# A change to a kernel

A Trainium2 kernel in raw Bass. Each change is traced through the code before it is run; then its result is given, and at the end why.

## The inputs

From the reference program:

~~~python
D_MODEL = 1024
BATCH = 1
SEQ = 1024
DEPTH = 2
N_META = 16
N_A_LAYERS = DEPTH // 2
N_B_LAYERS = DEPTH - N_A_LAYERS
SSM_GROUP = 16
SSM_GROUPS = D_MODEL // SSM_GROUP
SSM_STATE = 64
DT_MIN = 1e-3
DT_MAX = 1e-1
HEAD_DIM = 64
N_Q_HEADS = D_MODEL // HEAD_DIM
N_KV_HEADS = 4
GQA_GROUP = N_Q_HEADS // N_KV_HEADS
KV_DIM = N_KV_HEADS * HEAD_DIM
WINDOW = 128
BLOCK = 128
PAD_FRONT = BLOCK - N_META
NEG = -1e30
N_EXPERT_GROUPS = 4
EXPERTS_PER_GROUP = 8
N_EXPERTS = N_EXPERT_GROUPS * EXPERTS_PER_GROUP
TOP_K = 2
D_EXPERT = D_MODEL // 2
MOE_BLOCK = 128
RMS_EPS = 1e-6
kernel_name = 'yoco_s5_swa_sink_hier_moe'
F32 = jnp.float32
_drawn_inputs = setup_inputs
def setup_inputs(seed: int = 0) -> dict:
    key = jax.random.key(seed)
    ks = iter(jax.random.split(key, 40))
    nrm = lambda shape, s: jax.random.normal(next(ks), shape, F32) * s
    G, P, C = SSM_GROUPS, SSM_STATE, SSM_GROUP
    a_im0 = jnp.pi * jnp.arange(P, dtype=F32)
    return {
        'x': nrm((BATCH, SEQ, D_MODEL), 1.0),
        'meta_tokens': nrm((N_META, D_MODEL), 1.0),
        'norm_mix': 1.0 + nrm((DEPTH, D_MODEL), 0.02),
        'norm_ffn': 1.0 + nrm((DEPTH, D_MODEL), 0.02),
        'norm_kv': 1.0 + nrm((D_MODEL,), 0.02),
        'norm_final': 1.0 + nrm((D_MODEL,), 0.02),
        'ssm_a_re': -0.5 * jnp.exp(nrm((N_A_LAYERS, G, P), 0.05)),
        'ssm_a_im': a_im0 + nrm((N_A_LAYERS, G, P), 0.01),
        'ssm_log_dt': jax.random.uniform(next(ks), (N_A_LAYERS, G), F32,
                                         minval=math.log(DT_MIN), maxval=math.log(DT_MAX)),
        'ssm_b_re': nrm((N_A_LAYERS, G, P, C), (2 * C) ** -0.5),
        'ssm_b_im': nrm((N_A_LAYERS, G, P, C), (2 * C) ** -0.5),
        'ssm_c_re': nrm((N_A_LAYERS, G, C, P), P ** -0.5),
        'ssm_c_im': nrm((N_A_LAYERS, G, C, P), P ** -0.5),
        'ssm_d': nrm((N_A_LAYERS, D_MODEL), 1.0),
        'ssm_w_glu': nrm((N_A_LAYERS, D_MODEL, 2 * D_MODEL), D_MODEL ** -0.5),
        'w_kv': nrm((D_MODEL, 2 * KV_DIM), D_MODEL ** -0.5),
        'b_kv': nrm((2 * KV_DIM,), 0.01),
        'w_q': nrm((N_B_LAYERS, D_MODEL, D_MODEL), D_MODEL ** -0.5),
        'b_q': nrm((N_B_LAYERS, D_MODEL), 0.01),
        'attn_sinks': nrm((N_B_LAYERS, N_Q_HEADS), 1.0),
        'w_o': nrm((N_B_LAYERS, D_MODEL, D_MODEL), D_MODEL ** -0.5),
        'b_o': nrm((N_B_LAYERS, D_MODEL), 0.01),
        'moe_w_grp': nrm((DEPTH, D_MODEL, N_EXPERT_GROUPS), D_MODEL ** -0.5),
        'moe_b_grp': nrm((DEPTH, N_EXPERT_GROUPS), 0.01),
        'moe_w_exp': nrm((DEPTH, D_MODEL, N_EXPERTS), D_MODEL ** -0.5),
        'moe_b_exp': nrm((DEPTH, N_EXPERTS), 0.01),
        'moe_w_gate': nrm((DEPTH, N_EXPERTS, D_MODEL, D_EXPERT), D_MODEL ** -0.5),
        'moe_w_up': nrm((DEPTH, N_EXPERTS, D_MODEL, D_EXPERT), D_MODEL ** -0.5),
        'moe_w_down': nrm((DEPTH, N_EXPERTS, D_EXPERT, D_MODEL), D_EXPERT ** -0.5),
    }
def setup_inputs(seed=0):
    import zlib
    import numpy as np
    out = dict(_drawn_inputs(seed))
    spreads = {}
    factors = {'norm_kv': 3.253,
     'norm_final': 7.325,
     'ssm_a_re': 39.04,
     'b_q': 6.917,
     'attn_sinks': 5.462,
     'b_kv': 6.367,
     'b_o': 5.643}
    for name, (base, spread) in spreads.items():
        noise = np.random.default_rng([zlib.crc32(name.encode()), seed]).standard_normal(out[name].shape)
        drawn = base * np.exp(spread * noise) if base else spread * noise
        out[name] = __import__('jax').numpy.asarray(drawn.astype(out[name].dtype))
    for name, factor in factors.items():
        out[name] = (out[name] * factor).astype(out[name].dtype)
    return out
~~~

## The kernel

This version passes the check below. Parts that the changes do not touch are left out, as marked.

~~~python
import math
from contextlib import ExitStack
import numpy as np
import concourse.bass as bass
from concourse import mybir
F32 = mybir.dt.float32
F32R = mybir.dt.float32r
F16 = mybir.dt.float16
I32 = mybir.dt.int32
U32 = mybir.dt.uint32
ALU = mybir.AluOpType
ACT = mybir.ActivationFunctionType
AX = mybir.AxisListType
D = 1024
SEQ = 1024
N_META = 16
T_ALL = SEQ + N_META
P = 128
DC = D // P
XT = SEQ // P
EPS = 1e-6
G = 64
C = 16
S = 64
# ... lines 25 to 47 left out
def tile_rows(i):
    return P if i < XT else N_META
def semaphore_source(nc, ctx, prefix):
# ... lines 51 to 54 left out
    def sem(name):
        sems.append(nc.alloc_semaphore(name=prefix + name))
        return sems[-1]
# ... lines 58 to 60 left out
    half = DC // W_KV
# ... lines 62 to 68 left out
def phase_mixer(nc, t):
    NT = XT + 1
# ... lines 71 to 78 left out
    NQ = 4
    QW = D // NQ
    BANKS = 6
    RW = G * NCH
# ... lines 83 to 86 left out
    with ExitStack() as ctx:
        def sb(name, shape, dt=F32):
            return ctx.enter_context(nc.sbuf_tensor("mix_" + name, shape, dt))
# ... lines 90 to 94 left out
        sem = semaphore_source(nc, ctx, "mix_")
# ... lines 96 to 129 left out
        z_cb = s1[:, Z0 + 8 * NCH:Z0 + 8 * NCH + D].rearrange("p (s g c) -> p s g c", s=L, c=C)
        z_hi, z_lo = (over(f"z_{x}", [P, CB, SEQ], at, F32R) for x, at in (("hi", r4_at), ("lo", r3_at)))
        HALF = 4 * RW // 2
        w_hi = [over(f"w_hi{b}", [P, DC, 2 * QW], at, F32R) for b, at in enumerate((r2_at, r1_at + HALF))]
        w_lo = [over(f"w_lo{b}", [P, DC, 2 * QW], at, F32R) for b, at in enumerate((r2_at + HALF, s1_at))]
        rot_at, rot_w = region("rot", 4 * J * BLK)
        rot = rot_w[:, :].rearrange("p (o a k) -> p o a k", o=2, k=BLK)
        xm = rot_w[0:N_META, 0:D]
        sig, val = (rot_w[:, q * 2 * QW:(q + 1) * 2 * QW].rearrange("p (b m) -> p b m", b=2) for q in range(2))
# ... lines 139 to 143 left out
        lam_w = sb("lam", [P, D])
# ... lines 145 to 151 left out
        mhalf = sb("mhalf", [P, 1])
        ptiny = sb("ptiny", [1, 1])
        ss = sb("ss", [P, NT])
        rstd = sb("rstd", [P, NT])
        zm = sb("zm", [P, 2, G])
        pick = zm[0:2, :, :].rearrange("p n g -> p (n g)")
# ... lines 158 to 163 stand in the diff
        psr = ctx.enter_context(nc.psum_tensor("mix_psr", [P, 4, 512], F32))
        x_in = [sem(f"x_in{q}") for q in range(L)]
        h_out = [sem(f"h_out{b}") for b in range(HB)]
        w_in = [sem(f"w_in{b}") for b in range(2)]
        lam_in, gd_in, xm_in, b_in, c_in, xm_out, xm2_in, tm_in, h_in, zm_out, zm_in, gain_in = (
            sem(x) for x in ("lam_in", "gd_in", "xm_in", "b_in", "c_in", "xm_out", "xm2_in", "tm_in", "h_in",
                             "zm_out", "zm_in", "gain_in"))
        ident_step, consts_set, pads_set, pool_step, dve_step = (
            sem(x) for x in ("ident_step", "consts_set", "pads_set", "pool_step", "dve_step"))
# ... lines 173 to 175 left out
        gd_copied, trig_done, squares_done, c_copied, uc_done, h_copied, vt_done, st_in, carry_set = (
            sem(x) for x in ("gd_copied", "trig_done", "squares_done", "c_copied", "uc_done", "h_copied", "vt_done",
# ... lines 178 to 181 left out
        angle_ready, rstd_done, xn_done, bbar_done, dd_done, ca_done, ucm_done, v_done, carries_done, corr_done = (
            sem(x) for x in ("angle_ready", "rstd_done", "xn_done", "bbar_done", "dd_done", "ca_done", "ucm_done",
# ... lines 184 to 189 stand in the diff
            sem(x) for x in ("z_lo_done", "zm_lo_done", "w_lo_done", "val_done", "h_done"))
        def h_groups(q):
            g0 = 8 * (q // 2) + q % 2
            return slice(g0, g0 + 7, 2)
# ... lines 194 to 198 left out
        block = ctx.enter_context(nc.Block())
        @block.sync
        def _(sp):
            for q, src in enumerate((t["ssm_a_re"][0], t["ssm_a_im"][0])):
                sp.dma_start(l_raw[:, q, :], src.rearrange("(j r) p -> j (r p)", r=2)).then_inc(lam_in, 16)
            sp.dma_start(ldt, t["ssm_log_dt"][0].rearrange("(j r) -> j r", r=2)).then_inc(lam_in, 16)
            for x, src in enumerate((t["norm_mix"][0], t["ssm_d"][0])):
# ... lines 206 to 209 left out
            for q in range(L):
                sp.dma_start(xs[:, q, :], t["x"][0].rearrange("(n s) d -> s n d", s=L)[L - 1 - q]).then_inc(x_in[q], 16)
                if q == 3:
                    for x, src in enumerate((t["ssm_b_re"][0], t["ssm_b_im"][0])):
# ... lines 214 to 218 left out
            sp.wait_ge(xn_done, 1)
            sp.dma_start(xm_dram, xm).then_inc(xm_out, 16)
            sp.wait_ge(xm_out, 16)
            sp.wait_ge(xn_done, NT)
# ... lines 223 to 255 left out
            sp.dma_start(t["gain"][:, :], t["norm_ffn"][0].partition_broadcast(P)).then_inc(gain_in, 16)
            sp.wait_ge(gain_in, 16)
        @block.gpsimd
        def _(pool):
            nc.gpsimd.memset(mhalf[:], -0.5).then_inc(consts_set, 1)
            nc.gpsimd.memset(halfpi[:], math.pi / 2).then_inc(consts_set, 1)
# ... lines 262 to 271 left out
            pool.wait_ge(consts_set, 2)
            for k, (squares, rows, cols) in enumerate(((1, N_META, slice(XT, NT)), (5, P, slice(0, 4)), (9, P, slice(4, XT)))):
                pool.wait_ge(squares_done, squares)
                nc.gpsimd.tensor_scalar(ss[0:rows, cols], ss[0:rows, cols], 1.0 / D, EPS,
                                        ALU.mult, ALU.add).then_inc(pool_step, 1)
                pool.wait_ge(pool_step, k + 1)
                nc.gpsimd.tensor_tensor(rstd[0:rows, cols], ss[0:rows, cols],
                                        mhalf[0:rows, :].to_broadcast([rows, cols.stop - cols.start]),
                                        ALU.pow).then_inc(rstd_done, 1)
# ... lines 281 to 287 left out
        def _(act):
            def norm_inputs(first):
                act.wait_ge(rstd_done, 2 + first // 4)
                for q in range(first, first + 4):
                    nc.scalar.mul(xt[:, :, q, :], xs[:, q, :].rearrange("p (g c) -> p g c", c=C), rstd[:, q:q + 1]
                                  ).then_inc(xn_done, 1)
# ... lines 294 to 296 left out
            nc.scalar.activation(xm_sq, xm, ACT.Square, accum_out=ss[0:N_META, XT:NT]).then_inc(squares_done, 1)
            for q in range(L):
                if q == 4:
                    act.wait_ge(consts_set, 2)
# ... lines 301 to 304 left out
                    act.wait_ge(rstd_done, 1)
                    nc.scalar.mul(xm, xm, rstd[0:N_META, XT:NT]).then_inc(xn_done, 1)
                    norm_inputs(0)
                act.wait_ge(x_in[q], 16)
                nc.scalar.activation(sq[:, q], xs[:, q, :], ACT.Square,
                                     accum_out=ss[:, q:q + 1]).then_inc(squares_done, 1)
            act.wait_ge(squares_done, NT)
# ... lines 312 to 359 left out
            for u in range(NU + 2):
# ... lines 361 to 380 left out
                                       "p (g s c) -> p g s c", g=4, s=L)).then_inc(zcb_done, 1)
                if u in (NU - 3, NU - 1):
# ... lines 383 to 388 stand in the diff
                        split_w(q + 1, half)
                if q == 0:
                    act.wait_ge(zm_in, 32)
                    nc.scalar.copy(z_meta[:, :, 0:N_META], zmr[:].rearrange("p b n s -> p b (n s)")).then_inc(zm_hi_done, 1)
                for i in range(NT):
                    k, n = q * NT + i, tile_rows(i)
                    if i == XT - 1:
                        act.wait_ge(meta_mm, q + 1)
                        nc.scalar.copy(m_hi[:, :], acc(q * NT + XT)[0:MR, :]).then_inc(m_hi_done, 1)
                    act.wait_ge(acc_done, k + 1)
# ... lines 399 to 404 stand in the diff
            def link(ins):
                ins.then_inc(dve_step, 1)
                steps[0] += 1
                dve.wait_ge(dve_step, steps[0])
# ... lines 409 to 423 left out
            def cmul(o_r, o_i, a_r, a_i, b_r, b_i, m):
                tm_ = tmp[:, 0:m * J].rearrange("p (k j) -> p k j", j=J)
                br, bi = (b.unsqueeze(1).to_broadcast([P, m, J]) for b in (b_r, b_i))
# ... lines 427 to 434 left out
            V.tensor_copy(l_raw[:, 2, :].rearrange("p (r s) -> p r s", r=2),
                          ldt.unsqueeze(2).to_broadcast([J, 2, S])).then_inc(ldt_spread, 1)
# ... lines 437 to 470 left out
            dve.wait_ge(squares_done, 1)
# ... lines 472 to 501 left out
            for e in range(4):
                powers_of(e, bb_re, bb_im, v_re, v_im, 1, L - 1, 1, v_done)
                if e == 2:
                    dve.wait_ge(xm_t, 1)
                    dve.wait_ge(squares_done, NT)
# ... lines 507 to 582 left out
            for q in range(NQ):
# ... lines 584 to 586 left out
                for i in range(NT):
# ... lines 588 to 593 left out
                    if k >= 2:
                        dve.wait_ge(h_done, k - 1)
# ... lines 596 to 599 left out
                    V.tensor_tensor(hq, hq, val[0:n, k % 2, :], ALU.add).then_inc(h_done, 1)
        @block.tensor
        def _(pe):
            T = nc.tensor
            rows = [slice(r * S, (r + 1) * S) for r in range(2)]
            pe.wait_ge(ident_step, 2)
# ... lines 606 to 615 left out
            pe.wait_ge(xn_done, NT)
# ... lines 617 to 773 left out
DH = 64
# ... lines 775 to 789 left out
def projections(nc, t, sb, sem, ident, mhalf, ss, rstd, ps_x, acc):
    NT = XT + 1
# ... lines 792 to 811 left out
    gain_in, bias_in, bo_in, bo_added, k_copied = (
        sem("prj_" + x) for x in ("gain_in", "bias_in", "bo_in", "bo_added", "k_copied"))
    h_new, squares_done, ss_scaled, rstd_done, xn_done, xt_mm, xt_hi, xt_lo = (
        sem("prj_" + x) for x in ("h_new", "squares_done", "ss_scaled", "rstd_done", "xn_done", "xt_mm", "xt_hi",
# ... lines 816 to 832 left out
    def project_sp(sp):
# ... lines 834 to 839 left out
        sp.wait_ge(squares_done, NT)
# ... lines 841 to 851 left out
    def project_pool(pool):
        G_ = nc.gpsimd
        for j, i in enumerate(TILE_ORDER):
            n = tile_rows(i)
            pool.wait_ge(squares_done, j + 1)
            G_.tensor_scalar(ss[0:n, i:i + 1], ss[0:n, i:i + 1], 1.0 / D, EPS, ALU.mult, ALU.add).then_inc(ss_scaled, 1)
            pool.wait_ge(ss_scaled, j + 1)
            G_.tensor_tensor(rstd[0:n, i:i + 1], ss[0:n, i:i + 1], mhalf[0:n, :], ALU.pow).then_inc(rstd_done, 1)
        pool.wait_ge(gain_in, 16)
        pool.wait_ge(bo_in, 16)
        pool.wait_ge(xn_done, NT)
        for n in range(Q0, NC):
# ... lines 864 to 867 left out
            G_.tensor_tensor(h[:, i, :], h[:, i, :], sq[:, :], ALU.add).then_inc(bo_added, 1)
        pool.wait_ge(bo_added, XT)
    def project_act(act):
        A = nc.scalar
        A.dma_start(bv[:, :], t["b_kv"][KV:].partition_broadcast(P)).then_inc(bias_in, 16)
# ... lines 873 to 876 left out
        A.dma_start(g_q[:, :], t["norm_mix"][1].rearrange("(p c) -> p c", c=DC)).then_inc(gain_in, 16)
        def squares(j):
            i, n = TILE_ORDER[j], tile_rows(TILE_ORDER[j])
            act.wait_ge(h_new, 2 * (j + 1))
            if j:
                act.wait_ge(squares_done, j)
            A.activation(sq[0:n, :], h[0:n, i, :], ACT.Square, accum_out=ss[0:n, i:i + 1]).then_inc(squares_done, 1)
        def hi_part(j):
            act.wait_ge(xt_mm, j + 1)
            A.copy(split(x_hi, TILE_ORDER[j]), turned(j)).then_inc(xt_hi, 1)
        def normalize(j):
            i, n = TILE_ORDER[j], tile_rows(TILE_ORDER[j])
            act.wait_ge(rstd_done, j + 1)
            if j >= 2:
                act.wait_ge(xt_mm, j - 1)
            A.activation(xn[0:n, j % 2, :], h[0:n, i, :], ACT.Copy, scale=rstd[0:n, i:i + 1]).then_inc(xn_done, 1)
# ... lines 893 to 898 left out
        for n in range(Q0, NC):
            act.wait_ge(gained, n - Q0 + 1)
            A.copy(w_hi[:, n % W_KV], w_raw[:, n % W_KV]).then_inc(w_hi_done, 1)
    def project_dve(dve):
        V = nc.vector
# ... lines 904 to 918 left out
        def store(k):
# ... lines 920 to 924 left out
            elif n < Q0:
# ... lines 926 to 931 left out
                for r in range(2):
                    rows = slice(r * DH, (r + 1) * DH)
# ... lines 934 to 956 left out
    def project_pe(pe):
        T = nc.tensor
        def turn(j):
            i, n = TILE_ORDER[j], tile_rows(TILE_ORDER[j])
            pe.wait_ge(xn_done, j + 1)
# ... lines 962 to 996 left out
def phase_moe(nc, t, layer, out=None):
    NT = XT + 1 if layer == 0 else XT
    last_layer = out is not None
# ... lines 1000 to 1007 left out
    NB = 6
# ... lines 1009 to 1013 left out
    with ExitStack() as ctx:
        def sb(name, shape, dt=F32):
            return ctx.enter_context(nc.sbuf_tensor(f"moe{layer}_{name}", shape, dt))
        def ps(name, banks):
            return ctx.enter_context(nc.psum_tensor(f"moe{layer}_{name}", [P, banks * 512], F32))
        sem = semaphore_source(nc, ctx, f"moe{layer}_")
# ... lines 1020 to 1022 left out
        mhalf = sb("mhalf", [P, 1])
        ss = sb("ss", [P, NT])
        rstd = sb("rstd", [P, NT])
        ps_g, ps_u, ps_ht, ps_m = ps("ps_g", 1), ps("ps_u", 1), ps("ps_ht", 1), ps("ps_m", 1)
        ps_y, ps_xt = ps("ps_y", 2), ps("ps_xt", 2)
        if not last_layer:
            project_sp, project_pool, project_act, project_dve, project_pe = projections(
                nc, t, sb, sem, ident, mhalf, ss, rstd, (ps_xt, ps_y), (ps_g, ps_u, ps_ht, ps_m))
# ... lines 1031 to 1067 left out
        after = sb("after", [1, XTR, N_EXP])
# ... lines 1069 to 1078 left out
        xg = sb("xg", [P, D])
# ... lines 1080 to 1084 left out
        y = sb("y", [P, D])
        ps_r = (ps_xt, ps_y)
        by_tile = ps_ht[:, 0:(NT + 1) * N_EXP].rearrange("p (e i) -> p i e", e=N_EXP)
# ... lines 1088 to 1095 stand in the diff
            sem(x) for x in ("xt_mm_r", "xt_cp_r", "lg_mm", "lg_biased", "lg_done", "exp_ready", "exp_done",
                             "dve_step", "mask_ready", "zero_set", "pfx_mm"))
        iotas_set, tiles_done, oh_done, slot_mm, rows_ready, list_ready = (
# ... lines 1099 to 1105 left out
        if last_layer:
            yc_in = [sem(f"yc_in{b}") for b in range(NB)]
        wkv_in, gained, wkv_hi, wkv_lo = (sem(x) for x in ("wkv_in", "gained", "wkv_hi", "wkv_lo"))
        y_free, h_new, fin_sq, fin_rstd, fin_done, out_done = (
# ... lines 1110 to 1115 stand in the diff
        def rows(i):
            return tile_rows(i)
        def lg_buffer(i):
            return i % 3 if i < XT else 3
        block = ctx.enter_context(nc.Block())
        @block.sync
        def _(sp):
            def load(k, expert):
                if k < 4:
                    src = (w_gate, w_up)[k // 2][expert][:, KC * (k % 2):KC * (k % 2 + 1), :]
                else:
                    src = w_down[expert][:, FW * (k - 4):FW * (k - 3), :]
                sp.dma_start(raw[:, k, :].rearrange("p (c f) -> p c f", c=KC if k < 4 else FW),
                             src).then_inc(raw_in[k], 16)
            sp.wait_ge(rt_zeroed, 2)
            sp.dma_start(w_rt[:, :, 0:N_GRP],
                         t["moe_w_grp"][layer].rearrange("(p c) n -> p c n", c=DC)).then_inc(rt_in, 16)
            sp.dma_start(w_rt[:, :, N_GRP:N_LG],
                         t["moe_w_exp"][layer].rearrange("(p c) n -> p c n", c=DC)).then_inc(rt_in, 16)
            sp.dma_start(b_rt[0:N_GRP, :], t["moe_b_grp"][layer].rearrange("(n o) -> n o", o=1),
# ... lines 1136 to 1146 stand in the diff
            sp.wait_ge(list_ready, 2)
            n_q = sp.value_load(n_more[0:1, 0:1], min_val=0, max_val=XTR) + N_EXP
            def load_of(k, tile, number):
                expert = sp.value_load(tile_exp[0:1, bass.ds(tile, 1)], min_val=0, max_val=N_EXP - 1)
                for i, kk in enumerate(k):
                    sp.wait_ge(lo_done, number + (i - NB + 1))
# ... lines 1153 to 1170 left out
            if last_layer:
                sp.dma_start(gain[:, :], t["norm_final"].partition_broadcast(P)).then_inc(gain_in, 16)
# ... lines 1173 to 1180 left out
            for i in range(NT if last_layer else 0):
                if i >= NB:
                    sp.wait_ge(h_new, 2 * (i - NB + 1))
                sp.dma_start(yc[0:rows(i), i % NB],
                             y_dram[2 * i * P:2 * (i * P + rows(i)), :].rearrange("(p k) d -> p k d", k=2)
                             ).then_inc(yc_in[i % NB], 16)
# ... lines 1187 to 1194 left out
        def _(pool):
            G_ = nc.gpsimd
            G_.memset(y[:, 0:1], 0.0).then_inc(y_free, 1)
            G_.memset(mhalf[:], -0.5).then_inc(consts_set, 1)
            make_identity(nc, pool, ident, ident_step)
            G_.memset(ones[:], 1.0).then_inc(consts_set, 1)
            pool.wait_ge(consts_set, 2)
            G_.affine_select(out=tri[:], in_=ones[:], compare_op=ALU.is_gt, fill=0.0, base=0,
                             pattern=[[1, P]], channel_multiplier=-1).then_inc(consts_set, 1)
            n_pool = [0]
            def link(ins):
                ins.then_inc(pool_step, 1)
                n_pool[0] += 1
                pool.wait_ge(pool_step, n_pool[0])
            def iota(dst, pattern, base, mult):
                n = int(np.prod([c for _, c in pattern]))
                link(G_.iota(iota_i[:, 0:n], pattern=pattern, base=base, channel_multiplier=mult))
                link(G_.tensor_copy(dst, iota_i[:, 0:n]))
            def constants(step):
# ... lines 1214 to 1219 left out
                elif step == 3:
                    iota(iota_t[:, :], [[1, TILES]], 0, 0)
                    link(G_.memset(rst[:], 1.0))
                    link(G_.memset(rst[:, :, 0:1], 0.0))
# ... lines 1224 to 1226 left out
                elif step == 5:
                    if NT > XT:
                        for k in range(2):
                            c = code[:, k, XT:NT]
                            link(G_.affine_select(out=c, in_=c, compare_op=ALU.is_gt, fill=0.0, base=N_META,
                                                  pattern=[[0, 1]], channel_multiplier=-1))
# ... lines 1233 to 1243 stand in the diff
            pool.wait_ge(iotas_set, 1)
            def column(dst, idx, tile, step):
                pool.wait_ge(rows_ready, 1)
                G_.tensor_copy(dst[:, :], idx[:, bass.ds(tile, 1)]).then_inc(ix_step, 1)
                pool.wait_ge(ix_step, step)
                G_.tensor_tensor(unit[:, 0:1], mhalf[:, :], mhalf[:, :], ALU.mult)
            last_x, last_y = pool.to_reg(ROWS - 1), pool.to_reg(2 * ROWS - 1)
            def gather(index):
                G_.indirect_dma_start(xg[:, :], None, xn_dram[:, :],
                                      bass.IndirectOffsetOnAxis(index.bitcast(U32), 0),
                                      bounds_check=last_x, oob_is_err=False).then_inc(xg_in, 16)
            def scatter(tile, step):
                column(si, idx_out, tile, step)
                G_.indirect_dma_start(y_dram[:, :], bass.IndirectOffsetOnAxis(si[:, :].bitcast(U32), 0),
                                      y[:, :], None,
                                      bounds_check=last_y, oob_is_err=False).then_inc(y_out, 16)
                pool.wait_ge(y_out, tile * 16 + 16)
                G_.tensor_tensor(unit[:, 1:2], mhalf[:, :], mhalf[:, :], ALU.mult).then_inc(y_free, 1)
            pool.wait_ge(rows_ready, 1)
            gather(idx_in[:, 0:1])
            pool.wait_ge(list_ready, 2)
            n_q = pool.value_load(n_more[0:1, 0:1], min_val=0, max_val=XTR) + N_EXP
            for tile in range(1, 3):
# ... lines 1267 to 1278 left out
            if last_layer:
                for i in range(NT):
                    pool.wait_ge(fin_sq, i + 1)
                    s_i, r_i = ss[:, i:i + 1], rstd[:, i:i + 1]
                    link(G_.tensor_scalar(s_i, s_i, 1.0 / D, EPS, ALU.mult, ALU.add))
                    G_.tensor_tensor(r_i, s_i, mhalf[:, :], ALU.pow).then_inc(fin_rstd, 1)
            else:
                project_pool(pool)
# ... lines 1287 to 1302 stand in the diff
                n = rows(i)
                A.copy(xt_r[:, i % 2, :, 0:n],
                       ps_r[i % 2].rearrange("p (c m) -> p c m", c=DC)[:, :, 0:n]).then_inc(xt_cp_r, 1)
                if i in EARLY:
                    k = EARLY.index(i)
                    act.wait_ge(raw_in[k], 16)
                    A.copy(hi[:, first_pieces(k) % 3, :], raw[:, k, :]).then_inc(hi_done, 3 if k == 0 else 1)
            act.wait_ge(exp_ready, 1)
            A.activation(eg[:, :, :], eg[:, :, :], ACT.Exp).then_inc(exp_done, 1)
            act.wait_ge(exp_ready, 2)
            A.activation(col["e2"][:, :], col["e2"][:, :], ACT.Exp).then_inc(exp_done, 1)
            act.wait_ge(list_ready, 2)
            n_q = act.value_load(n_more[0:1, 0:1], min_val=0, max_val=XTR) + N_EXP
            def split_hi(number, k, loads):
                act.wait_ge(raw_in[k], loads)
                act.wait_ge(w_used, number - 2)
                A.copy(hi[:, slot(number, k), :], raw[:, k, :]).then_inc(hi_done, 1)
            def slot(number, k):
                return number % 3 if isinstance(number, int) else k % 3
            def x_hi_part(e):
                act.wait_ge(xt_mm, e + 1)
                A.copy(x_hi[:, :, :].rearrange("p c m -> p (c m)"), ps_xt[:, :]).then_inc(xt_hi, 1)
            def silu_of(e):
                act.wait_ge(w_used, 4 if isinstance(e, int) and e == 0 else e * 6 + 2)
                A.activation(silu[:, :], ps_g[:, :], ACT.Silu).then_inc(silu_done, 1)
            def hidden_hi_part(e):
                act.wait_ge(ht_mm, e + 1)
                A.copy(h_hi[:, :, :].rearrange("p c m -> p (c m)"), ps_ht[:, :]).then_inc(ht_hi, 1)
            def store_y(e, used):
                act.wait_ge(w_used, used)
                act.wait_ge(y_free, e + 1)
                A.copy(y[:, :], ps_y[:, :]).then_inc(y_done, 1)
            act.wait_ge(x0_mm, 1)
            A.copy(x_hi[:, 0:KC, :].rearrange("p c m -> p (c m)"), ps_xt[:, 0:512]).then_inc(x0_hi, 1)
            act.wait_ge(xt_mm, 1)
            A.copy(x_hi[:, KC:, :].rearrange("p c m -> p (c m)"), ps_xt[:, 512:]).then_inc(xt_hi, 1)
# ... lines 1339 to 1360 left out
            for k in range(2):
                act.wait_ge(raw_in[k], n_q * 16 + 16)
                act.wait_ge(w_used, n_q * 6 + k - 2)
                A.copy(hi[:, k, :], raw[:, k, :]).then_inc(hi_done, 1)
            hidden_hi_part(n_q - 1)
            store_y(n_q - 2, n_q * 6)
            if not last_layer:
                for n in range(W_KV):
                    act.wait_ge(gained, n + 1)
                    A.copy(t["w_hi"][:, n], t["w_raw"][:, n]).then_inc(wkv_hi, 1)
            store_y(n_q - 1, n_q * 6 + 2)
            if last_layer:
                for i in range(NT):
# ... lines 1374 to 1376 left out
                    A.activation(xg[:, :], h[:, i, :], ACT.Square, accum_out=ss[:, i:i + 1]).then_inc(fin_sq, 1)
# ... lines 1378 to 1380 left out
        def _(dve):
            V = nc.vector
            n_dve = [0]
            def link(ins):
# ... lines 1385 to 1390 stand in the diff
            dve.wait_ge(ident_step, 2)
            V.tensor_tensor(fold[:, :], ident[:, 0:N_LG], ident[:, P // 2:P // 2 + N_LG], ALU.add).then_inc(fold_set, 1)
            if NT > XT:
                link(V.memset(lg_t[:, lg_buffer(XT), :], 0.0))
            def logits(i):
                if i == 0:
                    dve.wait_ge(b_rt_in, 32)
# ... lines 1398 to 1400 left out
                V.tensor_scalar(lg_t[:, lg_buffer(i), 0:rows(i)], ps_lg[i % 2][:, 0:rows(i)], b_rt[:, 0:1], None,
                                ALU.add).then_inc(lg_biased, 1)
            def first_lo(k):
                n = first_pieces(k)
                dve.wait_ge(hi_done, n + 1)
                V.tensor_tensor(lo[:, n % 3, :], raw[:, k, :], hi[:, n % 3, :].bitcast(F32),
# ... lines 1407 to 1413 stand in the diff
                V.scalar_tensor_tensor(xn[0:n, i % XB, :], h[0:n, i, :], rstd[0:n, i:i + 1], gain[0:n, :],
                                       ALU.mult, ALU.mult).then_inc(xn_done, 1)
# ... lines 1416 to 1425 left out
            def over_last(x, n):
                return x.unsqueeze(2).to_broadcast([P, NT, n])
            def over_tiles(x):
                return x.unsqueeze(2).to_broadcast([P, N_EXP, RT - 1])
            def first_max(values, n, top, weights, first, onehot):
                link(V.reduce_max(top, values, AX.X))
                link(V.tensor_tensor(weights, values, over_last(top, n), ALU.is_equal))
                link(V.tensor_tensor(weights, weights,
                                     desc[:, E_GRP - n:].unsqueeze(1).to_broadcast([P, NT, n]), ALU.mult))
                link(V.reduce_max(first, weights, AX.X))
# ... lines 1436 to 1439 left out
            g_b = ohg[:, :, :].unsqueeze(3).to_broadcast([P, NT, N_GRP, E_GRP])
# ... lines 1441 to 1572 left out
            def final_scale(i):
                if i == 0:
                    dve.wait_ge(gain_in, 16)
# ... lines 1576 to 1578 left out
            for i in range(NT if last_layer else 0):
                n = rows(i)
                dve.wait_ge(yc_in[i % NB], 16 * (i // NB + 1))
# ... lines 1582 to 1591 left out
        def _(pe):
# ... lines 1593 to 1596 left out
            pe.wait_ge(ident_step, 2)
            spare_products(8)
            def tile_logits(i):
                if i == 0:
                    pe.wait_ge(rt_in, 32)
# ... lines 1602 to 1610 left out
            def turn_logits(i):
                pe.wait_ge(lg_biased, i + 1)
                if i == 0:
                    pe.wait_ge(fold_set, 1)
                T.matmul(lg[:, i, :], lg_t[:, lg_buffer(i), :], fold[:, :], start=True, stop=True).then_inc(lg_done, 1)
            for i in range(NT):
                n = rows(i)
                pe.wait_ge(xn_done, i + 1)
# ... lines 1619 to 1632 left out
            pe.wait_ge(consts_set, 3)
# ... lines 1634 to 1711 left out
            if not last_layer:
                pe.wait_ge(wkv_lo, W_KV)
                project_pe(pe)
def phase_attend(nc, t):
    H2 = 2
    HALF = D // 2
# ... lines 1718 to 1724 left out
    with ExitStack() as ctx:
        def sb(name, shape, dt=F32):
            return ctx.enter_context(nc.sbuf_tensor("att_" + name, shape, dt))
        def ps(name, shape):
            return ctx.enter_context(nc.psum_tensor("att_" + name, shape, F32))
        sem = semaphore_source(nc, ctx, "att_")
        ident = sb("ident", [P, P])
        own_only = sb("own_only", [P, P])
        is_own = sb("is_own", [P, P])
# ... lines 1734 to 1739 stand in the diff
        sm = sb("sm", [P, 2, ROW])
        nm = sb("nm", [P, 2, H2])
# ... lines 1742 to 1753 left out
        ps_y = ps("ps_y", [P, 512])
        w_in = [sem(f"w_in{b}") for b in range(4)]
# ... lines 1756 to 1762 stand in the diff
            sem(x) for x in ("sc_mm", "sm_done", "nm_done", "exp_done", "rinv_done", "norm_done", "pt_mm",
                             "pt_done", "pv_mm", "o_hi_done", "o_lo_done", "y_mm", "h_done"))
# ... lines 1765 to 1778 left out
        block = ctx.enter_context(nc.Block())
        @block.sync
        def _(sp):
            sp.dma_start(sinks[:, :], t["attn_sinks"][0].partition_broadcast(P)).then_inc(small_in, 16)
            sp.wait_ge(v_meta_zeros, 1)
# ... lines 1784 to 1791 left out
            sp.dma_start(t["gain"][:, :], t["norm_ffn"][1].partition_broadcast(P)).then_inc(gain_in, 16)
            sp.wait_ge(gain_in, 16)
        @block.gpsimd
        def _(pool):
            nc.gpsimd.memset(v_meta[:], 0.0).then_inc(v_meta_zeros, 1)
            make_identity(nc, pool, ident, ident_step)
            G_ = nc.gpsimd
            G_.memset(pr[:, :, HEAD:SECOND], 0.0).then_inc(zeros_set, 1)
            G_.memset(own_only[:], 0.0).then_inc(mask_step, 1)
            G_.memset(is_own[:], 1.0).then_inc(mask_step, 1)
            G_.memset(own_t[:], 1.0).then_inc(mask_step, 1)
# ... lines 1803 to 1807 left out
            for s in range(NS):
# ... lines 1809 to 1811 left out
                G_.tensor_copy(sm[:, s % 2, 0:SECOND + HEAD:SECOND + HEAD - 1], sinks[:, 2 * c:2 * c + 2]).then_inc(sink_set, 1)
        @block.scalar
        def _(act):
            A = nc.scalar
            def copy_prev(s):
# ... lines 1817 to 1820 left out
                A.copy(window(sm, s), banks(s)[:, :, prev:prev + P]).then_inc(prev_set, 1)
            def exps(s):
# ... lines 1823 to 1825 left out
                for r in range(2):
                    A.activation(head(pr, s, r), head(sm, s, r), ACT.Exp, bias=nm[:, s % 2, r:r + 1],
                                 accum_out=rs[:, s % 2, r:r + 1]).then_inc(exp_done, 1)
            def copy_weights(s):
# ... lines 1830 to 1832 left out
                A.copy(pt[:, s % 2, 0:2 * P], ps_t[:, s % 2, 0:2 * P]).then_inc(wt_set, 1)
                A.copy(pt[0:3 * N_META, s % 2, 2 * P:], ps_t[0:3 * N_META, s % 2, 2 * P:3 * P]).then_inc(pt_done, 1)
            def o_hi_part(s):
                c, i = s % DC, s // DC
                act.wait_ge(pv_mm, s + 1)
# ... lines 1838 to 1844 stand in the diff
                if s >= 1:
                    copy_weights(s - 1)
                if s >= 2:
                    o_hi_part(s - 2)
                for k in SPLITS[s] if s in SPLITS else ():
                    act.wait_ge(w_in[k % 4], 16 * (k // 4 + 1))
                    A.copy(wo_hi[:, k % DC, k // DC * HALF:(k // DC + 1) * HALF], raw[:, k % 4, :]).then_inc(w_hi_done, 1)
# ... lines 1852 to 1857 stand in the diff
            def scores(s):
                own, prev, meta = key_run(s // DC)[1:]
                dve.wait_ge(sc_mm, s + 1)
# ... lines 1861 to 1863 left out
                if s < DC:
                    V.tensor_tensor(window(sm, s), own_scores, own_only[:].unsqueeze(1).to_broadcast([P, H2, P]),
                                    ALU.add).then_inc(score_step, 1)
                else:
                    dve.wait_ge(prev_set, s - DC + 1)
                    V.copy_predicated(window(sm, s), is_own[:].bitcast(U32).unsqueeze(1).to_broadcast([P, H2, P]),
# ... lines 1870 to 1874 left out
                V.reduce_max(nm[:, s % 2, :], sm[:, s % 2, 0:2 * SECOND].rearrange("p (r m) -> p r m", r=H2)[:, :, 0:HEAD], AX.X,
# ... lines 1876 to 1883 left out
            def keep_own(s):
# ... lines 1885 to 1887 left out
                V.tensor_tensor(p_own[:, s % 2, :].rearrange("p (r m) -> p r m", r=H2),
                                pt[:, s % 2, 0:2 * P].rearrange("p (r m) -> p r m", r=H2),
                                own_t[:].unsqueeze(1).to_broadcast([P, H2, P]), ALU.mult).then_inc(own_set, 1)
# ... lines 1891 to 1895 left out
            def add_projection(i, half):
                dve.wait_ge(y_mm, 2 * i + half + 1)
                hs = h[:, i, 512 * half:512 * half + 512]
                V.tensor_tensor(hs, hs, y_bank(i, half), ALU.add).then_inc(h_done, 1)
            dve.wait_ge(ident_step, 2)
# ... lines 1901 to 1931 left out
        def _(pe):
# ... lines 1933 to 1971 left out
            def project(i, half, cs):
# ... lines 1973 to 1975 left out
                if cs[0] == 0 and 2 * i + half and (i, half) != (XT - 1, 1):
                    pe.wait_ge(h_done, 2 * i + half)
# ... lines 1978 to 1991 left out
            pe.wait_ge(ident_step, 2)
# ... lines 1993 to 2009 left out
def program(nc, arrays):
    t = {name: nc.dram_tensor(name, a.shape, F32, kind="ExternalInput").ap() for name, a in arrays.items()}
    out = nc.dram_tensor("out", (1, SEQ, D), F32, kind="ExternalOutput").ap()
    for name, shape in (("xm_dram", [N_META, D]), ("h_dram", [C, G, HW]), ("zm_dram", [2 * G * C * L]),
                        ("xn_dram0", [T_ALL, D]), ("y_dram0", [2 * T_ALL, D]),
                        ("xn_dram1", [SEQ, D]), ("y_dram1", [2 * SEQ, D])):
        t[name] = nc.dram_tensor(name, shape, F32).ap()
    with ExitStack() as ctx:
# ... lines 2018 to 2023 stand in the diff
        at = t["qkv_at"] = aligned(nc.sbuf_base)
        for name, shape in (("q_t", [P, DC, SEQ]), ("k_t", [P, N_KV, K_W]), ("v_sb", [P, XT + 1, KV])):
# ... lines 2026 to 2032 left out
        with ExitStack() as att:
            att.enter_context(nc.sbuf_tensor("qkv", [P, (t["qkv_end"] - t["qkv_at"]) // 4], F32))
# ... lines 2035 to 2044 left out
~~~

## The check

Each version is built for the chip and then run in the instruction-level simulator with its race detector on. The run must end, and the outputs must be finite and agree with the reference within bounds. A version can fail by a data race, a semaphore race, a deadlock, NaN or inf, wrong values, a read of memory that it has not written, or a refusal by the build. The simulator fills memory that was never written with NaN and refuses most reads of bytes that still belong to an earlier tile.

## Change 1, to the kernel above

~~~diff
--- before.py
+++ after.py
@@ -158,6 +158,7 @@
         zmt = sb("zmt", [P, C, L])
         zmr = sb("zmr", [P, CB, 2, L])
         z_meta = sb("z_meta", [P, CB, 2 * N_META], F32R)
+        junk = sb("junk", [P, QW])
         m_hi, m_lo, meta_sum = (over("meta_" + x, [MR, n], at, F32R) for x, n, at in (
             ("hi", 2 * QW, rot_at + 16 * QW), ("lo", 2 * QW, pw_at), ("sum", N_META, rot_at + 24 * QW)))
         pst = ctx.enter_context(nc.psum_tensor("mix_pst", [P, 2, D], F32))
@@ -184,6 +185,7 @@
                              "v_done", "carries_done", "corr_done"))
         ldt_spread, gw_set, g_in, g_mm, pick_set = (sem(x) for x in ("ldt_spread", "gw_set", "g_in", "g_mm", "pick_set"))
         pb_done, rot_set, carries_begun = sem("pb_done"), sem("rot_set"), sem("carries_begun")
+        sq_done = sem("sq_done")
         meta_sum_set, meta_mm, m_hi_done, m_lo_done = (
             sem(x) for x in ("meta_sum_set", "meta_mm", "m_hi_done", "m_lo_done"))
         z_lo_done, zm_lo_done, w_lo_done, val_done, h_done = (
@@ -383,6 +385,14 @@
                     split_w(0, (u + 3 - NU) // 2)
             act.wait_ge(zm_mm, 1)
             nc.scalar.copy(zmt[:], pst[:, 1, 0:P].rearrange("p (s c) -> p c s", c=C)).then_inc(zmt_done, 1)
+            def squares(k):
+                q, i = k // NT, k % NT
+                n = tile_rows(i)
+                act.wait_ge(h_done, k + 1)
+                if k:
+                    act.wait_ge(sq_done, k)
+                nc.scalar.activation(junk[0:n, :], h[0:n, i, q * QW:(q + 1) * QW], ACT.Square,
+                                     accum_out=t["ssq"][0:n, i, q:q + 1]).then_inc(sq_done, 1)
             for q in range(NQ):
                 if q + 1 < NQ:
                     for half in range(2):
@@ -399,6 +409,9 @@
                     if k >= 2:
                         act.wait_ge(val_done, k - 1)
                     nc.scalar.activation(sig[0:n, k % 2, :], acc(k)[0:n, QW:2 * QW], ACT.Sigmoid).then_inc(sig_done, 1)
+                    if k:
+                        squares(k - 1)
+            squares(NQ * NT - 1)
         @block.vector
         def _(dve):
             steps = [0]
@@ -1088,8 +1101,8 @@
         ps_lg = (ps_m, ps_g)
         lg = ps_u[:, 0:NT * N_LG].rearrange("p (i n) -> p i n", n=N_LG)
         rt_zeroed, fold_set = sem("rt_zeroed"), sem("fold_set")
-        ident_step, consts_set, rt_in, b_rt_in, gain_in, squares_done, pool_step, rstd_done, xn_done = (
-            sem(x) for x in ("ident_step", "consts_set", "rt_in", "b_rt_in", "gain_in", "squares_done",
+        ident_step, consts_set, rt_in, b_rt_in, gain_in, summed, pool_step, rstd_done, xn_done = (
+            sem(x) for x in ("ident_step", "consts_set", "rt_in", "b_rt_in", "gain_in", "summed",
                              "pool_step", "rstd_done", "xn_done"))
         xn_out = [sem(f"xn_out{b}") for b in range(XB)]
         xt_mm_r, xt_cp_r, lg_mm, lg_biased, lg_done, exp_ready, exp_done, dve_step, mask_ready, zero_set, pfx_mm = (
@@ -1110,6 +1123,8 @@
             sem(x) for x in ("y_free", "h_new", "fin_sq", "fin_rstd", "fin_done", "out_done"))
         yc = raw[:, :, :].rearrange("p k (c d) -> p k c d", c=2)
         EARLY = (5, 6, 7)
+        SQ = 2 if last_layer else 4
+        norm_parts = ((P, slice(0, XT)),) + (((N_META, slice(XT, NT)),) if NT > XT else ())
         def first_pieces(k):
             return 2 + k
         slot_parts = [range(6 * b, min(6 * b + 6, 2 * NT)) for b in range(-(-2 * NT // 6))]
@@ -1136,11 +1151,14 @@
                          allow_slow_non_contiguous=True).then_inc(b_rt_in, 16)
             sp.dma_start(b_rt[N_GRP:N_LG, :], t["moe_b_exp"][layer].rearrange("(n o) -> n o", o=1),
                          allow_slow_non_contiguous=True).then_inc(b_rt_in, 16)
+            load(0, 0)
             for i in range(NT):
                 sp.wait_ge(xn_done, i + 1)
                 sp.dma_start(xn_dram[i * P:i * P + rows(i), :], xn[0:rows(i), i % XB, :]).then_inc(xn_out[i % XB], 16)
-                if i < NB:
+                if i in (1, 2):
                     load(i, 0)
+            for k in range(3, NB):
+                load(k, 0)
             for k in range(4):
                 sp.wait_ge(lo_done, first_pieces(k) + 1)
                 load(k, 1)
@@ -1233,11 +1251,13 @@
                     link(G_.iota(tile_exp[:, 0:N_EXP], pattern=[[1, N_EXP]], base=0, channel_multiplier=0))
                     link(G_.memset(ones_e[:], 1.0))
                     G_.memset(unit[:], 0.0).then_inc(iotas_set, 1)
+            for k, (n, cols) in enumerate(norm_parts):
+                pool.wait_ge(summed, k + 1)
+                s_i = ss[0:n, cols]
+                link(G_.tensor_scalar(s_i, s_i, 1.0 / D, EPS, ALU.mult, ALU.add))
+                G_.tensor_tensor(rstd[0:n, cols], s_i, mhalf[0:n, :].to_broadcast([n, cols.stop - cols.start]),
+                                 ALU.pow).then_inc(rstd_done, 1)
             for i in range(NT):
-                pool.wait_ge(squares_done, i + 1)
-                s_i, r_i = ss[0:rows(i), i:i + 1], rstd[0:rows(i), i:i + 1]
-                link(G_.tensor_scalar(s_i, s_i, 1.0 / D, EPS, ALU.mult, ALU.add))
-                G_.tensor_tensor(r_i, s_i, mhalf[0:rows(i), :], ALU.pow).then_inc(rstd_done, 1)
                 constants(i)
             for b in range(XB):
                 pool.wait_ge(xn_out[b], 16 * ((NT + XB - 1 - b) // XB))
@@ -1287,16 +1307,7 @@
         @block.scalar
         def _(act):
             A = nc.scalar
-            def squares(i):
-                if i:
-                    act.wait_ge(squares_done, i)
-                A.activation(xg[0:rows(i)], h[0:rows(i), i, :], ACT.Square,
-                             accum_out=ss[0:rows(i), i:i + 1]).then_inc(squares_done, 1)
-            squares(0)
-            squares(1)
             for i in range(NT):
-                if i + 2 < NT:
-                    squares(i + 2)
                 act.wait_ge(xt_mm_r, i + 1)
                 if i >= 2:
                     act.wait_ge(lg_mm, i - 1)
@@ -1385,6 +1396,8 @@
                 ins.then_inc(dve_step, 1)
                 n_dve[0] += 1
                 dve.wait_ge(dve_step, n_dve[0])
+            for n, cols in norm_parts:
+                V.reduce_sum(ss[0:n, cols], t["ssq"][0:n, cols, 0:SQ], AX.X).then_inc(summed, 1)
             V.memset(w_rt[:, :, N_LG:], 0.0).then_inc(rt_zeroed, 1)
             V.memset(b_rt[:, :], 0.0).then_inc(rt_zeroed, 1)
             V.memset(by_tile[:, 0, :], 0.0).then_inc(zero_set, 1)
@@ -1407,7 +1420,7 @@
                                 ALU.subtract).then_inc(lo_done, 3 if k == 0 else 1)
             for i in range(NT):
                 n = rows(i)
-                dve.wait_ge(rstd_done, i + 1)
+                dve.wait_ge(rstd_done, 1 if i < XT else 2)
                 if i >= XB:
                     dve.wait_ge(xt_mm_r, i - XB + 1)
                     dve.wait_ge(xn_out[i % XB], 16 * (i // XB))
@@ -1734,6 +1747,7 @@
         own_t = sb("own_t", [P, P])
         sinks = sb("sinks", [P, N_HEADS])
         raw = sb("raw", [P, 4, HALF])
+        junk = sb("junk", [P, HALF])
         lead(nc, sb, 0)
         wo_at = aligned(nc.sbuf_base)
         wo_hi, wo_lo = (sb(f"wo_{x}", [P, DC, D], F32R) for x in ("hi", "lo"))
@@ -1756,7 +1770,7 @@
         small_in, gain_in, ident_step, mask_step, sink_set, w_hi_done, w_lo_done = (
             sem(x) for x in ("small_in", "gain_in", "ident_step", "mask_step", "sink_set", "w_hi_done",
                              "w_lo_done"))
-        v_meta_zeros = sem("v_meta_zeros")
+        v_meta_zeros, sq_done = sem("v_meta_zeros"), sem("sq_done")
         zeros_set, v_meta_in, prev_set, score_step, wt_set, own_set, v_step_set = (
             sem(x) for x in ("zeros_set", "v_meta_in", "prev_set", "score_step", "wt_set", "own_set", "v_step_set"))
         sc_mm, sm_done, nm_done, exp_done, rinv_done, norm_done, pt_mm, pt_done, pv_mm, o_hi_done, o_lo_done, y_mm, h_done = (
@@ -1838,7 +1852,19 @@
                 if i >= 2 and c == 0:
                     act.wait_ge(y_mm, 2 * (i - 1))
                 A.copy(o_hi[:, i % 2, c, :], ps_o[:, 0:P]).then_inc(o_hi_done, 1)
+            def squares(i, half):
+                k = 2 * i + half
+                act.wait_ge(h_done, k + 1)
+                if k:
+                    act.wait_ge(sq_done, k)
+                A.activation(junk[:, :], h[:, i, 512 * half:512 * half + 512], ACT.Square,
+                             accum_out=t["ssq"][:, i, half:half + 1]).then_inc(sq_done, 1)
             for s in range(NS):
+                c, i = s % DC, s // DC
+                if i >= 1 and c == 6:
+                    squares(i - 1, 0)
+                if i >= 2 and c == 2:
+                    squares(i - 2, 1)
                 if DC <= s + 1 < NS:
                     copy_prev(s + 1)
                 exps(s)
@@ -1852,6 +1878,9 @@
             copy_weights(NS - 1)
             o_hi_part(NS - 2)
             o_hi_part(NS - 1)
+            squares(XT - 2, 1)
+            for half in range(2):
+                squares(XT - 1, half)
         @block.vector
         def _(dve):
             V = nc.vector
@@ -2018,6 +2047,7 @@
         t["h_at"] = -(-nc.sbuf_base // 32) * 32
         t["h"] = ctx.enter_context(nc.sbuf_tensor("h", [P, XT + 1, D], F32))
         t["gain"] = ctx.enter_context(nc.sbuf_tensor("gain", [P, D], F32))
+        t["ssq"] = ctx.enter_context(nc.sbuf_tensor("ssq", [P, P // 2], F32))[:, 0:4 * (XT + 1)].rearrange("p (i q) -> p i q", q=4)
         phase_mixer(nc, t)
         t["gates"] = ctx.enter_context(nc.sbuf_tensor("gates", [P, 2, XT + 1], F32))
         lead(nc, lambda *a: ctx.enter_context(nc.sbuf_tensor(*a, F32)), 0)
~~~

### Trace

1. Hunks in order.
   - Mixer: `junk` [P, 256] fp32 and the semaphore `sq_done`.
   - Mixer ACT: `squares(k)` squares one quarter of an `h` tile into `junk` and puts the row sum in `t["ssq"][.., i, q]`. aside, it is called after each sigmoid but the first, and once at the end.
   - MoE: `squares_done` becomes `summed`; `SQ` and `norm_parts` are added.
   - MoE SP: `load(0, 0)` goes ahead of the loop, loads 1 and 2 are at i = 1, 2, and loads 3 to 5 follow the loop.
   - MoE Pool: the rstd computation runs in one or two parts. MoE ACT: the squares are removed. MoE DVE: two `reduce_sum`, and new `rstd_done` thresholds.
   - Attention: `junk` [P, 512], `sq_done`, and squares of half tiles.
   - Program: `ssq` tensor, 64 fp32 per partition, viewed as 36 = 9 x 4.

2. Mixer coverage. NT is 9 and NQ is 4, so k runs 0..35. At k = 0 no square is issued; at k = 1 `squares(0)` runs; at k = 17 `squares(16)` takes q = 1, i = 7; at k = 35 `squares(34)` runs, and the trailing call is `squares(35)`, q = 3, i = 8, n = 16. Every (i, q) is written once, with the meta tile on 16 rows only. Input and output are both [n, 256] and the accumulator is [n, 1]. All are SBUF fp32, which ScalarE may read and write.

3. Does the mixer wait form a cycle? After sigmoid k, ACT waits `h_done >= k`. The DVE add for k-1 ends in `.then_inc(h_done, 1)` and needs the sigmoid of k-1, which ACT issued one trip before. At a quarter boundary, say k = 9, ACT has required only `h_done >= 8` before it starts `split_w` for the next quarter. It therefore never waits for an add whose weights it has yet to split.

4. The meta copy is the tighter case. ACT copies `m_hi` at i = 7, now after `squares(5)`, which needs `h_done >= 6`. A cycle would need DVE to wait for `m_hi_done` before its add of i = 5 or earlier. The previous code already demanded `val_done >= 5` on ACT at i = 6, so only a DVE wait at i = 5 would newly close a cycle. The DVE lines that place this wait are left out. ACT's own copy stands at `i == XT - 1`, and nothing printed puts the DVE wait earlier.

5. Does a square race with an add? `squares(k)` waits `h_done >= k + 1`, and the add line is `hq, hq, val ... ALU.add`. Later adds touch other tiles or other quarters. The successive writes of `junk` are ordered by `act.wait_ge(sq_done, k)`, and DVE never touches `junk`. The definition of `hq` is left out; an `[n, QW]` block of tile i fits `val`'s shape.

6. `ssq` handed to the next phase. MoE DVE begins with `V.reduce_sum(ss[0:n, cols], t["ssq"][0:n, cols, 0:SQ], AX.X)` and no semaphore wait. The last writer is ACT in the previous `nc.Block()`. The removed `squares(0)` likewise read `h` on ACT at the start of the phase, and the mixer's printed DVE code ends in the add to `h`. No printed wait consumed that last add, so the old ACT read of tile 8 was ordered by the block exit. The same exit must order ACT's writes before DVE's read. The Trainium skill does not say what a block exit does; the printed code shows only that cross-engine SBUF data was carried over it.

7. Shapes of the sums. For layer 0, part one is [128, 8, 4] to [128, 8] and part two is [16, 1, 4] to [16, 1]; both match. For layer 1 NT = 8 and SQ = 2, so one part reads [128, 8, 2]. Stale columns 2 and 3 from the mixer are excluded. Rows 16..127 of tile 8 were never written and are not read.

8. Pool. `summed` goes 1, 2 from DVE alone; Pool waits 1, then 2. The scale step goes through `link`, so the `pow` reads a completed `ss`. This meets the page "GPSIMD Engine Reference" of the Trainium skill, which says consecutive Pool instructions do not order the cores. `mhalf` is complete after `pool.wait_ge(consts_set, 2)`, and its broadcast is [128, 8] or [16, 1]. No PSUM operand appears. DVE waits `rstd_done` 1 for i < 8 and 2 for i = 8; layer 1 never asks for 2.

9. Which edges vanished with the removed squares? Formerly the xn of tile i+2 came after ACT's copy of tile i-1. The buffer `xn[.., i % XB]` is guarded by `xt_mm_r` and `xn_out`, and its readers are PE and the DMA, not ACT. `xt_r` is still guarded by `lg_mm`. `xg` only loses a writer. Pool's constants end in `iotas_set`; the DVE line that consumes it is left out, and no printed line shows DVE leaning on `rstd_done` for the constants.

10. SP order. ACT at i = 5, 6, 7 waits `raw_in[0]`, `[1]`, `[2]`. Load 0 precedes the loop, load 1 needs `xn_done >= 2` and load 2 needs 3. None depends on ACT trip 5. Loads 3 to 5 come after xn 8 (layer 1: xn 7); EARLY has only three pieces, so no printed router step needs them. The following waits are `lo_done >= 3, 4, 5, 6`; the last needs piece 3, whose load has been issued by then. Each `raw_in[k]` still receives load (k, 0) before (k, 1).

11. Could the earlier `load(0, 0)` overwrite something live? It writes `raw[:, 0, :]`, now possibly before xn 0. The operands of xn 0 are `h`, `rstd` and `gain`, separate tensors by name. `raw`'s allocation is left out. The preceding phases' printed SP code ends with a wait on `gain_in`.

12. Attention coverage. Squares occur at s = 14 (k = 0), 18 (k = 1), 22 (k = 2), ..., 58 (k = 11), 62 (k = 12), and after the loop k = 13, 14, 15. The order is strict, so `sq_done >= k` can always be met. All columns 0 and 1 of tiles 0..7 are written. The later adds go to other half tiles, so there is no overlap with a read.

13. Is there a cycle in attention? At s = 18 ACT waits `h_done >= 2`. The existing wait `y_mm >= 2` for `o_hi_part(16)` sits in the same trip, but after `exps(18)` and `copy_weights(17)`. The new wait is therefore earlier and also needs the DVE add. At s = 14 it needs the add of (0, 0); its last `o_hi` input, s = 7, was issued in trip 9, which leaves four trips. A cycle requires PE or DVE to place that projection or add behind something that ACT issues after the square at s = 14 (`copy_prev(15)` and `exps(14)` come next), or the add of (0, 1) behind something that it issues after the square at s = 18. The lines that schedule `project` and `add_projection` are left out, so this stays open. The trips c = 6 and c = 2 are four apart, which fits halves spread over four trips each.

14. Space and alignment. Growth is 1,280 bytes in the mixer, 2,304 in attention and 256 in MoE. Totals cannot be formed from the printed lines. `ssq` is 256 bytes, so the 32-byte placement of later tensors is kept. One more semaphore in each of two phases is small.

15. Forecast. No certain fault appears. The riskiest access is DVE's unguarded read of `ssq`, closed by the block exit that already carried `h` to ACT. The open risk is a wait cycle on ACT in attention at s = 14 or 18, then the DVE meta wait in the mixer, then space. The counts, shapes and thresholds all agree, so a pass is the likelier end.

Verdict before the run: it passes the check (chance of passing: 80 in 100).

### Result

The version produced NaN or inf.

~~~text
NonfiniteError: moe0_ps_xt has 70 nan elements, 0.1068115234375%
~~~

## Trying a fix

The message gives 70 NaN in `moe0_ps_xt`; 70 at 0.1068115234375% means a read of 65536 elements, the size of `ps_xt[:, 0:512]` or of `ps_xt[:, 512:]`, which ACT copies for the first gathered tile. A router read spans 1024 columns. `gather` uses `bounds_check=last_x, oob_is_err=False`, so the rows of padding slots stay as they were. The removed `squares(0)` had filled all of `xg` with finite values; step 9 dismissed that as a lost writer. Now those rows hold what earlier phases left. Likely the 70 come from padding rows that meet never written columns, which a transpose carries into `ps_xt`. `xg` must be written in full before the first gather, in both layers. Pool issues that gather, so a linked Pool memset orders it directly.

~~~diff
--- before.py
+++ after.py
@@ -1260,4 +1260,5 @@
             for i in range(NT):
                 constants(i)
+            link(G_.memset(xg[:, :], 0.0))
             for b in range(XB):
                 pool.wait_ge(xn_out[b], 16 * ((NT + XB - 1 - b) // XB))
~~~

All 128 rows of `xg` are zero before `gather(idx_in[:, 0:1])`, and `link` waits for the memset on `pool_step` before Pool issues the DMA. Later gathers leave zeros or earlier rows in padding slots, all finite. The extra `pool_step` count comes after the constants, and `n_pool` follows it, so earlier thresholds hold. No space is added. The remaining risks are the wait cycle in attention, which this failure may have hidden, and left-out users of `xg`. Chance of passing: 85 in 100.

The patched version passed the check.

The run confirms that a full write of `xg` before the first gather cures the fault in the simulator; it was not run on a chip. Layer 1's memset was not tested alone, and the reading of 70 rests on left-out lines, as does the statement that padding slots carry an index past `last_x`. "A router read spans 1024 columns" is false for tile 8: n = 16 gives 128. Pool's later work now waits for the memset.

## Why change 1 failed

The rule comes from the code and the check: a row that a bounds-checked gather skips is not written, and the simulator fills memory never written with NaN. Before the change these rows were protected by `rows(0)` = 128, which made the scratch output of `squares(0)` cover the whole buffer.

A chip would read whatever bits lay there. Whether these reach a kept row is unclear; that was not run.

The trace in hindsight. Step 9 went wrong: "`xg` only loses a writer". It listed removed ordering edges but assumed that the scratch values were dead, without asking who reads `xg` next and whether the next writer covers every row.

Step 15 carried the miss into "No certain fault appears" and ranked wait cycles and space as the open risks. The patched version keeps those waits and allocations and passes, so the run ends and the build has room; it does not have those faults in the simulator.

Steps 7, 10 and 12 hold: squares at s = 14, 18, 22, 58 and 62, sums over 4 and 2 columns, and `lo_done` thresholds 3 to 6.

To carry over. When a change removes an instruction whose output looked like scratch, find the next reader of that buffer and check that the remaining writers cover every element it reads. An indirect gather with `oob_is_err=False` puts new data in every row only if every index is within its bounds.
